# A change to a kernel

A Trainium2 kernel in Tile. Each change is traced through the code before it is run; then its result is given, and at the end why.

## The reference

~~~python
import math
import jax, jax.numpy as jnp
from jax import lax
import numpy as np
D_MODEL = 2048
BATCH = 1
SEQ = 1024
DEPTH = 1
N_MIXERS = 3
HEAD_DIM = 64
N_HEADS = D_MODEL // HEAD_DIM
BRANCH = N_HEADS * HEAD_DIM
N_KV_A = N_HEADS // 8
KV_A = N_KV_A * HEAD_DIM
WINDOW = 128
BLOCK = 128
NORM_EPS = 1e-6
NEG = -1e30
A_COLS = BRANCH + 2 * KV_A + BRANCH
B_COLS = 4 * BRANCH
C_COLS = 4 * BRANCH + N_HEADS
kernel_name = "hybrid_swa_stickbreak_fox_trunk"
def _n_layers_of(kind):
    return sum(1 for i in range(DEPTH) if i % N_MIXERS == kind)
def _alibi_slopes(n):
    return jnp.asarray(2.0 ** (-8.0 * np.arange(1, n + 1, dtype=np.float32) / n), dtype=jnp.float32)
def rmsnorm(x, g):
    xf = x.astype(jnp.float32)
    r = lax.rsqrt(jnp.mean(xf * xf, axis=-1, keepdims=True) + NORM_EPS)
    return (xf * r * g.astype(jnp.float32)).astype(x.dtype)
def swa_sink_mixer(h, w_in, sinks):
    B, S, _ = h.shape
    nb = S // BLOCK
    G = N_HEADS // N_KV_A
    q, k, v, z = jnp.split(h @ w_in, [BRANCH, BRANCH + KV_A, BRANCH + 2 * KV_A], axis=-1)
    q = q.reshape(B, nb, BLOCK, N_KV_A, G, HEAD_DIM).astype(jnp.float32)
    k = k.reshape(B, nb, BLOCK, N_KV_A, HEAD_DIM).astype(jnp.float32)
    v = v.reshape(B, nb, BLOCK, N_KV_A, HEAD_DIM).astype(jnp.float32)
    def band(a):
        prev = jnp.concatenate([jnp.zeros_like(a[:, :1]), a[:, :-1]], axis=1)
        return jnp.concatenate([prev, a], axis=2)
    kb, vb = band(k), band(v)
    scores = jnp.einsum('bnqhgd,bnkhd->bnhgqk', q, kb) * (HEAD_DIM ** -0.5)
    qi = jnp.arange(BLOCK)[:, None]
    kj = jnp.arange(2 * BLOCK)[None, :]
    dist = (qi + BLOCK - kj).astype(jnp.float32)
    s_pos = jnp.arange(nb)[:, None, None] * BLOCK - BLOCK + kj[None]
    valid = (dist >= 0) & (dist < WINDOW) & (s_pos >= 0)
    slopes = _alibi_slopes(N_HEADS).reshape(N_KV_A, G)
    scores = scores - slopes[:, :, None, None] * dist
    scores = jnp.where(valid[None, :, None, None], scores, NEG)
    sink = sinks.astype(jnp.float32).reshape(N_KV_A, G)
    sink_col = jnp.broadcast_to(sink[None, None, :, :, None, None], scores.shape[:-1] + (1,))
    p = jax.nn.softmax(jnp.concatenate([scores, sink_col], axis=-1), axis=-1)[..., :-1]
    o = jnp.einsum('bnhgqk,bnkhd->bnqhgd', p, vb).reshape(B, S, BRANCH)
    return o, z
def stick_breaking_mixer(h, w_in):
    B, S, _ = h.shape
    nb = S // BLOCK
    q, k, v, z = jnp.split(h @ w_in, 4, axis=-1)
    q = q.reshape(B, nb, BLOCK, N_HEADS, HEAD_DIM).transpose(1, 0, 3, 2, 4).astype(jnp.float32)
    k = k.reshape(B, S, N_HEADS, HEAD_DIM).astype(jnp.float32)
    v = v.reshape(B, S, N_HEADS, HEAD_DIM).astype(jnp.float32)
    s_pos = jnp.arange(S)
    scale = HEAD_DIM ** -0.5
    def block(args):
        qb, n = args
        t_pos = n * BLOCK + jnp.arange(BLOCK)
        logits = jnp.einsum('bhqd,bshd->bhqs', qb, k) * scale
        before = s_pos[None, :] < t_pos[:, None]
        log_fail = jnp.where(before, jax.nn.log_sigmoid(-logits), 0.0)
        incl = lax.cumsum(log_fail, axis=3, reverse=True)
        suffix = jnp.concatenate([incl[..., 1:], jnp.zeros_like(incl[..., :1])], axis=-1)
        a = jnp.where(before, jnp.exp(jax.nn.log_sigmoid(logits) + suffix), 0.0)
        return jnp.einsum('bhqs,bshd->bqhd', a, v)
    o = lax.map(block, (q, jnp.arange(nb)))
    o = o.transpose(1, 0, 2, 3, 4).reshape(B, S, BRANCH)
    return o, z
def forgetting_mixer(h, w_in, b_f):
    B, S, _ = h.shape
    nb = S // BLOCK
    q, k, v, z, f_logit = jnp.split(h @ w_in, [BRANCH, 2 * BRANCH, 3 * BRANCH, 4 * BRANCH], axis=-1)
    log_f = jax.nn.log_sigmoid(f_logit.astype(jnp.float32) + b_f.astype(jnp.float32))
    cum = lax.cumsum(log_f, axis=1).transpose(0, 2, 1)
    q = q.reshape(B, nb, BLOCK, N_HEADS, HEAD_DIM).transpose(1, 0, 3, 2, 4).astype(jnp.float32)
    cq = cum.reshape(B, N_HEADS, nb, BLOCK).transpose(2, 0, 1, 3)
    k = k.reshape(B, S, N_HEADS, HEAD_DIM).astype(jnp.float32)
    v = v.reshape(B, S, N_HEADS, HEAD_DIM).astype(jnp.float32)
    s_pos = jnp.arange(S)
    scale = HEAD_DIM ** -0.5
    def block(args):
        qb, cqb, n = args
        t_pos = n * BLOCK + jnp.arange(BLOCK)
        logits = jnp.einsum('bhqd,bshd->bhqs', qb, k) * scale + cqb[..., :, None] - cum[:, :, None, :]
        causal = s_pos[None, :] <= t_pos[:, None]
        p = jax.nn.softmax(jnp.where(causal, logits, NEG), axis=-1)
        return jnp.einsum('bhqs,bshd->bqhd', p, v)
    o = lax.map(block, (q, cq, jnp.arange(nb)))
    o = o.transpose(1, 0, 2, 3, 4).reshape(B, S, BRANCH)
    return o, z
def setup_inputs(seed: int = 0) -> dict:
    key = jax.random.key(seed)
    ks = jax.random.split(key, 12)
    n_a, n_b, n_c = _n_layers_of(0), _n_layers_of(1), _n_layers_of(2)
    f32 = jnp.float32
    nrm = jax.random.normal
    return {
        "x": nrm(ks[0], (BATCH, SEQ, D_MODEL), f32),
        "g_pre": 1.0 + 0.02 * nrm(ks[1], (DEPTH, D_MODEL), f32),
        "g_post": 1.0 + 0.02 * nrm(ks[2], (DEPTH, D_MODEL), f32),
        "w_in_a": nrm(ks[3], (n_a, D_MODEL, A_COLS), f32) * D_MODEL ** -0.5,
        "w_out_a": nrm(ks[4], (n_a, BRANCH, D_MODEL), f32) * BRANCH ** -0.5,
        "sinks_a": 0.5 * nrm(ks[5], (n_a, N_HEADS), f32),
        "w_in_b": nrm(ks[6], (n_b, D_MODEL, B_COLS), f32) * D_MODEL ** -0.5,
        "w_out_b": nrm(ks[7], (n_b, BRANCH, D_MODEL), f32) * BRANCH ** -0.5,
        "w_in_c": nrm(ks[8], (n_c, D_MODEL, C_COLS), f32) * D_MODEL ** -0.5,
        "b_f_c": 1.0 + 5.0 * jax.random.uniform(ks[9], (n_c, N_HEADS), f32),
        "w_out_c": nrm(ks[10], (n_c, BRANCH, D_MODEL), f32) * BRANCH ** -0.5,
    }
def reference(x, g_pre, g_post, w_in_a, w_out_a, sinks_a, w_in_b, w_out_b, w_in_c, b_f_c, w_out_c):
    for i in range(DEPTH):
        kind, j = i % N_MIXERS, i // N_MIXERS
        h = rmsnorm(x, g_pre[i])
        if kind == 0:
            o, z = swa_sink_mixer(h, w_in_a[j], sinks_a[j])
            w_out = w_out_a[j]
        elif kind == 1:
            o, z = stick_breaking_mixer(h, w_in_b[j])
            w_out = w_out_b[j]
        else:
            o, z = forgetting_mixer(h, w_in_c[j], b_f_c[j])
            w_out = w_out_c[j]
        y = (o.astype(z.dtype) * jax.nn.silu(z)) @ w_out
        x = x + rmsnorm(y, g_post[i])
    return x
_drawn_inputs = setup_inputs
def setup_inputs(seed=0):
    import zlib
    import numpy as np
    out = dict(_drawn_inputs(seed))
    spreads = {}
    factors = {}
    for name, (base, spread) in spreads.items():
        noise = np.random.default_rng([zlib.crc32(name.encode()), seed]).standard_normal(out[name].shape)
        drawn = base * np.exp(spread * noise) if base else spread * noise
        out[name] = __import__('jax').numpy.asarray(drawn.astype(out[name].dtype))
    for name, factor in factors.items():
        out[name] = (out[name] * factor).astype(out[name].dtype)
    return out
~~~

## The kernel

This version passes the check below. Parts that the changes do not touch are left out, as marked.

~~~python
from contextlib import ExitStack
import numpy as np
import concourse.bass as bass
import concourse.tile as tile
from concourse import mybir
from concourse.masks import make_identity
from concourse._compat import with_exitstack
F32 = mybir.dt.float32
F32R = mybir.dt.float32r
BF16 = mybir.dt.bfloat16
I32 = mybir.dt.int32
U32 = mybir.dt.uint32
AF = mybir.ActivationFunctionType
ALU = mybir.AluOpType
AX = mybir.AxisListType
P = 128
D = 2048
SEQ = 1024
HALF = 512
NB = HALF // P
KC = D // P
NH = 32
HD = 64
NKV = 4
NPAIR = NH // 2
COL_K = D
COL_V = D + NKV * HD
COL_Z = D + 2 * NKV * HD
EPS = 1e-6
NEG8 = -8e30
SLOPES = [float(s) for s in 2.0 ** (-8.0 * np.arange(1, NH + 1, dtype=np.float32) / NH)]
RAW_BUFS = 4
SPLIT_BUFS = 3
# ... lines 34 to 39 stand in the diff
    tc: tile.TileContext,
    x: bass.AP,
    g_pre: bass.AP,
    g_post: bass.AP,
    w_in: bass.AP,
    w_out: bass.AP,
    sinks: bass.AP,
    out: bass.AP,
):
    nc = tc.nc
    xf = x.rearrange("b s d -> (b s) d")
    of = out.rearrange("b s d -> (b s) d")
    w1 = w_in.rearrange("o k c -> (o k) c")
    w2 = w_out.rearrange("o k c -> (o k) c")
    const = ctx.enter_context(tc.tile_pool(name="const", bufs=1))
    kvp = ctx.enter_context(tc.tile_pool(name="kvp", bufs=1))
    hp = ctx.enter_context(tc.tile_pool(name="hp", bufs=1))
    up = ctx.enter_context(tc.tile_pool(name="up", bufs=1))
    gp = ctx.enter_context(tc.tile_pool(name="gp", bufs=RAW_BUFS))
    sm = ctx.enter_context(tc.tile_pool(name="sm", bufs=4))
    dram = ctx.enter_context(tc.tile_pool(name="dram", bufs=1, space=bass.MemoryType.DRAM))
    ps = ctx.enter_context(tc.tile_pool(name="ps", bufs=2, space=bass.MemoryType.PSUM))
    grow = const.tile([KC, P], F32, name="grow")
    nc.sync.dma_start(grow, g_pre.rearrange("o (k p) -> (o k) p", p=P))
    ident = const.tile([P, P], F32, name="ident")
    make_identity(nc, ident)
    setup = tc.tile_pool(name="setup", bufs=1)
# ... lines 67 to 69 left out
    nc.gpsimd.affine_select(
        out=maskf, in_=maskf, pattern=[[1, P]], compare_op=ALU.is_gt, fill=0.0, base=0, channel_multiplier=-1
    )
    mask = const.tile([P, P], U32, name="mask")
    nc.vector.tensor_copy(mask, maskf)
    disti = stp.tile([P, P], I32, name="disti")
    nc.gpsimd.iota(disti, pattern=[[-1, P]], base=0, channel_multiplier=1)
    distb = const.tile([P, P], F32, name="distb")
    nc.vector.tensor_copy(distb, disti)
    nc.vector.scalar_tensor_tensor(distb, maskf, float(P), distb, op0=ALU.mult, op1=ALU.add)
    nc.vector.tensor_scalar(distb, distb, -8.0, None, op0=ALU.mult)
    setup.__exit__(None, None, None)
    neg8 = const.tile([P, 1], F32, name="neg8")
    nc.vector.memset(neg8, NEG8)
    mhalf = const.tile([P, 1], F32, name="mhalf")
    nc.vector.memset(mhalf, -0.5)
    sink8 = const.tile([P, NH], F32, name="sink8")
    ssp = const.tile([P, 2, NB, 4], F32, name="ssp")
    r2 = const.tile([P, 2, NB], F32, name="r2")
    ssx = const.tile([P, NB, 4], F32, name="ssx")
    rcol = const.tile([P, NB], F32, name="rcol")
    rrow = const.tile([P, HALF], F32, name="rrow")
# ... lines 92 to 98 stand in the diff
        v = sm.tile([P, n], F32, tag="rs_v", name="rs_v")
        nc.vector.tensor_scalar(v, ss, 1.0 / D, rest, op0=ALU.mult, op1=ALU.add)
        r0 = sm.tile([P, n], F32, tag="rs_r", name="rs_r")
        nc.gpsimd.tensor_tensor(r0, v, mhalf.broadcast_to([P, n]) if n > 1 else mhalf, op=ALU.pow)
        w = sm.tile([P, n], F32, tag="rs_w", name="rs_w")
        nc.vector.scalar_tensor_tensor(w, r0, -0.5, r0, op0=ALU.mult, op1=ALU.mult)
        nc.vector.tensor_tensor(w, w, v, op=ALU.mult)
        nc.vector.scalar_tensor_tensor(dst, w, 1.5, r0, op0=ALU.add, op1=ALU.mult)
    def src_in(col, g):
        return w1[g * 512 : (g + 1) * 512, col : col + P].rearrange("(k p) c -> p k c", p=P)
    def src_v(g):
        return w1[g * 256 : (g + 1) * 256, COL_V : COL_V + 256].rearrange("(k p) c -> p k c", p=P)
    def src_out(c, k):
        return w2[k * P : (k + 1) * P, c * 512 : (c + 1) * 512]
    stream = []
    for g in range(8):
        stream.append((src_v(g), 2, "v0"))
    for half in range(2):
        if half:
            for g in range(8):
                stream.append((src_v(g), 2, "v"))
# ... lines 120 to 127 stand in the diff
            for k in range(KC):
                stream.append((src_out(c, k), 1, "out"))
# ... lines 130 to 136 stand in the diff
        while state["dma"] < min(limit, len(stream)):
            i = state["dma"]
            src, nk, _ = stream[i]
            raw = gp.tile([P, 512], F32, tag="raw", name="raw")
            nc.sync.dma_start(raw.rearrange("p (k c) -> p k c", k=nk) if nk > 1 else raw, src)
            raws[i] = raw
            state["dma"] += 1
    def pump_split(limit):
        while state["split"] < min(limit, len(stream)):
            i = state["split"]
            pump_dma(i + 1)
            raw = raws.pop(i)
            kind = stream[i][2]
            if isinstance(kind, int):
                hi, lo = wl[0][:, kind, :], wl[1][:, kind, :]
            else:
                hi = gp.tile([P, 512], F32R, tag="g_hi", name="g_hi", bufs=SPLIT_BUFS)
                lo = gp.tile([P, 512], F32R, tag="g_lo", name="g_lo", bufs=SPLIT_BUFS)
            nc.scalar.copy(hi, raw)
            nc.vector.tensor_tensor(lo, raw, hi.bitcast(F32), op=ALU.subtract)
            splits[i] = (hi, lo)
            state["split"] += 1
    def next_granule(look_split=LOOK_SPLIT, look_dma=LOOK_DMA):
        while isinstance(stream[state["use"]][2], int):
            state["use"] += 1
        i = state["use"]
        state["use"] += 1
        pump_split(i + 1 + look_split)
        pump_dma(i + 1 + look_dma)
        return splits.pop(i)
# ... lines 167 to 173 stand in the diff
        nc.scalar.activation(h[0][:, k, :], pt, AF.Copy, scale=gcol[:, k : k + 1])
        nc.vector.scalar_tensor_tensor(
            h[1][:, k, :], pt, gcol[:, k : k + 1], h[0][:, k, :].bitcast(F32), op0=ALU.mult, op1=ALU.subtract
        )
    def x_square(xs, c, junks, pin=lambda i: i):
        for b in range(NB):
            acc = ssx[:, b, c : c + 1]
            if b < 2:
                pin(nc.scalar.activation(junks[0], xs[:, b, :], AF.Square, accum_out=acc))
            else:
                pin(
                    nc.vector.tensor_tensor_reduce(
                        out=junks[1], in0=xs[:, b, :], in1=xs[:, b, :], scale=1.0, scalar=0.0,
                        op0=ALU.mult, op1=ALU.add, accum_out=acc,
                    )
                )
    def x_scales():
        ms = sm.tile([P, NB], F32, tag="ms", name="ms")
# ... lines 192 to 198 stand in the diff
    def broadcast_row(dst, row):
# ... lines 200 to 211 stand in the diff
        pk3 = k32.rearrange("p (b j) -> p b j", j=P)
        for i in range(2):
            kv = 2 * t + i
            src = pk3[i * HD : (i + 1) * HD]
            o = (1 - i) * HD
            a = i * HD
            kh = k_hi[a : a + HD, kv, 1:5, :]
            nc.scalar.copy(kh, src)
            nc.vector.tensor_copy(k_hi[o : o + HD, kv, 1:5, :], kh.bitcast(F32))
            nc.vector.tensor_tensor(k_lo[a : a + HD, kv, 1:5, :], src, kh.bitcast(F32), op=ALU.subtract)
            nc.vector.tensor_copy(k_lo[o : o + HD, kv, 1:5, :], k_lo[a : a + HD, kv, 1:5, :].bitcast(F32))
    def passes(gr, h):
        return ((gr[0], h[0]), (gr[1], h[0]), (gr[0], h[1]))
    def in_slot(acc, h, g, fresh, done):
        gr = next_granule()
        for i in range(4):
            k = g * 4 + i
            for j, (w, hh) in enumerate(passes(gr, h)):
                nc.tensor.matmul(
                    acc,
                    lhsT=w[:, i * P : (i + 1) * P],
                    rhs=hh[:, k, :],
# ... lines 234 to 245 stand in the diff
                else:
                    nc.tensor.matmul(
                        s_ps[:, hh, :],
                        lhsT=q,
                        rhs=kt[:, kv, b : b + 2, :].rearrange("p b j -> p (b j)"),
                        start=j == 0,
                        stop=j == 1,
                    )
        m3 = mask.unsqueeze(1).broadcast_to([P, 2, P])
        if first:
# ... lines 256 to 262 stand in the diff
            h = 2 * p + hh
# ... lines 264 to 270 stand in the diff
                op1=ALU.max,
                accum_out=m[:, hh : hh + 1],
            )
        nm = sm.tile([P, 2], F32, tag="nm", name="nm")
        nc.vector.tensor_scalar(nm, m, -0.125, None, op0=ALU.mult)
        den = sm.tile([P, 2], F32, tag="den", name="den")
        for hh in range(2):
            nc.scalar.activation(
                t[:, hh, :], t[:, hh, :], AF.Exp, bias=nm[:, hh : hh + 1], scale=0.125, accum_out=den[:, hh : hh + 1]
            )
        rec = sm.tile([P, 2], F32, tag="rec", name="rec")
# ... lines 282 to 396 stand in the diff
    def y_scale(half, b):
        ss = sm.tile([P, 1], F32, tag="ss", name="ss")
        nc.vector.tensor_reduce(ss, ssp[:, half, b, :], axis=AX.X, op=ALU.add)
        rsqrt(r2[:, half, b : b + 1], ss)
    def finalize(pool, b, c):
        rows, cols = slice(b * P, (b + 1) * P), slice(c * 512, (c + 1) * 512)
        yt = pool.tile([P, 512], F32, tag="xt1", name="fin_y", bufs=4)
        xt = pool.tile([P, 512], F32, tag="xt1", name="fin_x", bufs=4)
        nc.sync.dma_start(yt, y_dram[rows, cols])
        nc.sync.dma_start(xt, xf[rows, cols])
        def finish():
            nc.vector.scalar_tensor_tensor(yt, yt, r2[:, 0, b : b + 1], xt, op0=ALU.mult, op1=ALU.add)
# ... lines 409 to 420 stand in the diff
                    start=k == 0 and j == 0 and b % 2 == 0,
# ... lines 422 to 440 stand in the diff
        nc.vector.tensor_copy(gcol, gps)
        x_cols(2, 4)
        pump_dma(2)
        x_cols(4, 6)
        pump_split(1)
        pump_dma(3)
        pvs = v_accs()
        def x_piece(k):
            x_transpose(xall[:, :, k * P : (k + 1) * P], k, h0)
        x_piece(0)
        x_piece(1)
        x_cols(6, 8)
        nc.sync.dma_start(sink8, sinks.broadcast_to([P, NH]))
        nc.gpsimd.tensor_scalar(sink8, sink8, 8.0, None, op0=ALU.mult)
        for k in range(KC):
            if k % 2 == 0:
                gr = next_granule(1, 3)
                if k + 8 < KC:
                    x_cols(k + 8, k + 10)
            v_slot(pvs, h0, k, gr)
            if k + 2 < KC:
                x_piece(k + 2)
            if k == KC - 3:
                for c in range(3):
                    x_square(xall[:, :, c * 512 : (c + 1) * 512], c, junks, tc.keep_in_program_order)
            if k == KC - 1:
                x_square(xall[:, :, 3 * 512 :], 3, junks, tc.keep_in_program_order)
        x_scales()
        for b in range(NB):
# ... lines 470 to 491 stand in the diff
        hp.tile([P, KC, HALF], F32R, tag="hl", name="h_lo1"),
    )
    with tc.tile_pool(name="out0", bufs=1) as op:
        junks = [op.tile([P, 512], BF16, name=f"junk1{i}") for i in range(2)]
        xts = {}
        def prep_load(c):
            xts[c] = op.tile([P, NB, 512], F32, tag="xt", name="xt", bufs=1)
            nc.sync.dma_start(xts[c], x_src(1, c * 512, (c + 1) * 512))
        def chunk_load(k):
            xb = op.tile([P, HALF], F32, tag="xb", name="xb", bufs=2)
            for a in range(4):
                d0 = k * P + 32 * a
                nc.sync.dma_start(
                    xb[32 * a : 32 * a + 32, :].rearrange("j (c i) -> j c i", i=32),
                    xf[HALF:SEQ, d0 : d0 + 32].rearrange("(c j) i -> j c i", j=32),
                )
            xts["b", k] = xb
        def chunk_split(k):
            xt = op.tile([P, HALF], F32, tag="xtr", name="xtr", bufs=1)
            nc.vector.transpose(xt, xts.pop(("b", k)))
            nc.scalar.activation(h1[0][:, k, :], xt, AF.Copy, scale=gcol[:, k : k + 1])
            nc.vector.scalar_tensor_tensor(
# ... lines 514 to 533 stand in the diff
                y_evac(accs[b], 0, b, c, yg, gpo, junks[0])
                nc.sync.dma_start(y_dram[b * P : (b + 1) * P, c * 512 : (c + 1) * 512], yg)
    assert not events, sorted(events)
    pvs = v_accs()
    for k in range(KC):
        if k % 2 == 0:
            gr = next_granule()
        v_slot(pvs, h1, k, gr)
# ... lines 542 to 560 stand in the diff
    wl += (
        hp.tile([P, KC, 512], F32R, tag="hh", name="wl_hi"),
        hp.tile([P, KC, 512], F32R, tag="hl", name="wl_lo"),
    )
    with tc.tile_pool(name="out1", bufs=1) as op:
# ... lines 566 to 587 stand in the diff
        pump_split(len(stream))
        assert not events, sorted(events)
        gpo = op.tile([P, 512], F32, tag="gpo", name="gpo1", bufs=2)
        broadcast_row(gpo, g_post[:, 3 * 512 : 4 * 512])
        part = op.tile([P, NB], F32, name="part")
        nc.vector.tensor_reduce(part, ssp[:, 1, :, 0:3], axis=AX.X, op=ALU.add)
# ... lines 594 to 609 stand in the diff
                    )
            nc.scalar.activation(junk, acc, AF.Square, accum_out=ssp[:, 1, b, 3:4])
            rsqrt(r2[:, 1, b : b + 1], ssp[:, 1, b, 3:4], part[:, b : b + 1])
            nc.vector.tensor_tensor(yts[b][:, 3 * 512 :], acc, gpo, op=ALU.mult)
            for c in range(4):
                sl = slice(c * 512, (c + 1) * 512)
                nc.vector.scalar_tensor_tensor(
                    yts[b][:, sl], yts[b][:, sl], r2[:, 1, b : b + 1], xt[c], op0=ALU.mult, op1=ALU.add
                )
                nc.sync.dma_start(of[blk * P : (blk + 1) * P, sl], yts[b][:, sl])
_INS = ["x", "g_pre", "g_post", "w_in_a", "w_out_a", "sinks_a"]
def kernel(**inputs):
    import concourse.bacc as bacc
    from concourse.bass_utils import run_bass_kernel_spmd
    nc = bacc.Bacc("TRN2", target_bir_lowering=False, num_devices=1)
    arrays, args = {}, []
    for name in _INS:
        a = np.ascontiguousarray(inputs[name])
        arrays[f"in_{name}"] = a
        args.append(nc.dram_tensor(f"in_{name}", a.shape, mybir.dt.from_np(a.dtype), kind="ExternalInput").ap())
    args.append(nc.dram_tensor("out_0", (1, SEQ, D), F32, kind="ExternalOutput").ap())
# ... lines 631 to 634 left out
~~~

## The check

Each version is built for the chip and then run in the instruction-level simulator with its race detector on. The run must end, and the outputs must be finite and agree with the reference within bounds. A version can fail by a data race, a semaphore race, a deadlock, NaN or inf, wrong values, a read of memory that it has not written, or a refusal by the build. The simulator fills memory that was never written with NaN and refuses most reads of bytes that still belong to an earlier tile. Tile gives a tile its slot at its first write; tiles of one tag take their slots in the order in which the code first writes them, while other ready work may be reordered; a deadlock over slots is found when the kernel is built. The race detector takes semaphore waits and drains, with what follows from them, as order. Queue order serves between TensorE's matmuls and transposes, except in the row-tile case below; on another engine it does not order a compute instruction's write after an earlier compute instruction's read, whatever the distance. It also counts as data races, when nothing orders them, two engines on one PSUM bank and 32-partition quadrant, reads included; two matmuls from different row tiles of one tiling mode into one bank and quadrant; and two Pool instructions in which different Q7 cores both read or both write the same 16 partitions, the cores being counted from each operand's start partition. A wait on an engine's compute instruction covers its earlier compute instructions. Most reads of SBUF or PSUM bytes last written under another tensor's name are refused, padding included.

## Change 1, to the kernel above

~~~diff
--- before.py
+++ after.py
@@ -34,6 +34,8 @@
 LOOK_SPLIT = 2
 LOOK_DMA = 5
 WARM = 10
+F_BUFS = 1
+SPILL = 12
 @with_exitstack
 def tile_swa_layer(
     ctx: ExitStack,
@@ -92,7 +94,9 @@
     gcol = const.tile([P, KC], F32, name="gcol")
     k_hi = kvp.tile([P, NKV, 5, P], F32R, tag="kh", name="k_hi")
     k_lo = kvp.tile([P, NKV, 5, P], F32R, tag="kl", name="k_lo")
-    v_hl = kvp.tile([P, 5, NKV, P], F32R, tag="v", name="v_hl")
+    v_x = kvp.tile([P, 6, NKV, P], F32R, tag="v", name="v_x")
+    nc.gpsimd.memset(v_x[0:HD, 0, :, :].bitcast(F32), 0.0)
+    nc.gpsimd.memset(v_x[HD:P, 1, :, :].bitcast(F32), 0.0)
     y_dram = dram.tile([HALF, D], F32, name="y_dram")
     def rsqrt(dst, ss, rest=EPS):
         n = dst.shape[1]
@@ -120,8 +124,8 @@
         for t in range(2):
             for g in range(4):
                 stream.append((src_in(COL_K + t * P, g), 4, "k"))
-        for p in range(NPAIR):
-            for col in (p * P, COL_Z + p * P):
+        for p in range(0, NPAIR, 2):
+            for col in (p * P, (p + 1) * P, COL_Z + p * P, COL_Z + (p + 1) * P):
                 for g in range(4):
                     stream.append((src_in(col, g), 4, "in"))
         for c in range(3 if half else 4):
@@ -130,7 +134,7 @@
                 if half and c and k % 2:
                     kl = 8 * (c - 1) + k // 2
                     stream.append((src_out(3, kl), 1, kl))
-    state = {"dma": 0, "split": 0, "use": 0}
+    state = {"dma": 0, "split": 0, "use": 0, "part": 0, "take": 0}
     raws, splits = {}, {}
     wl = []
     def pump_dma(limit):
@@ -167,7 +171,7 @@
     def x_src(half, c0, c1):
         return xf[half * HALF : (half + 1) * HALF, c0:c1].rearrange("(b p) c -> p b c", p=P)
     def x_transpose(xs, k, h):
-        pt = ps.tile([P, NB, P], F32, tag="pt", name="pt_x")
+        pt = ps.tile([P, NB, P], F32, tag="pt" if k % 2 else "o", name="pt_x", bufs=1)
         for b in range(NB):
             nc.tensor.transpose(pt[:, b, :], xs[:, b, :], ident)
         pt = pt.rearrange("p b t -> p (b t)")
@@ -192,7 +196,7 @@
         nc.vector.tensor_reduce(ms, ssx, axis=AX.X, op=ALU.add)
         rsqrt(rcol, ms)
     def x_row():
-        pt = ps.tile([P, NB, P], F32, tag="pt", name="pt_r")
+        pt = ps.tile([P, NB, P], F32, tag="pt", name="pt_r", bufs=1)
         for b in range(NB):
             nc.tensor.transpose(pt[:, b, :], rcol[:, b : b + 1].broadcast_to([P, P]), ident)
         nc.scalar.copy(rrow, pt.rearrange("p b t -> p (b t)"))
@@ -200,12 +204,21 @@
         nc.sync.dma_start(dst, row.broadcast_to([P, dst.shape[1]]))
     def v_evac(pv, b):
         src = pv.rearrange("p (k d) -> p k d", d=HD)
-        r = rcol[:, b : b + 1]
-        vh = v_hl[:, b + 1, :, 0:HD]
-        nc.scalar.activation(vh, src, AF.Copy, scale=r)
-        nc.vector.scalar_tensor_tensor(
-            v_hl[:, b + 1, :, HD:P], src, r, vh.bitcast(F32), op0=ALU.mult, op1=ALU.subtract
-        )
+        for lo, idx in ((0, b + 1), (HD, b + 2)):
+            rows = slice(lo, lo + HD)
+            r = rcol[rows, b : b + 1]
+            vh = v_x[rows, idx, :, 0:HD]
+            nc.scalar.activation(vh, src[rows], AF.Copy, scale=r)
+            nc.vector.scalar_tensor_tensor(
+                v_x[rows, idx, :, HD:P], src[rows], r, vh.bitcast(F32), op0=ALU.mult, op1=ALU.subtract
+            )
+    def v_twice(pool, kv):
+        y = pool.tile([P, 2, NB, P], F32R, tag="vy", name="v_y", bufs=1)
+        for i, rows, idx in ((0, slice(0, HD), 0), (1, slice(HD, P), 2)):
+            src = v_x[rows, idx : idx + NB, kv, :].bitcast(F32)
+            nc.gpsimd.tensor_copy(y[0:HD, i], src)
+            nc.gpsimd.tensor_copy(y[HD:P, i], src)
+        return y
     def k_evac(pk, t):
         k32 = gp.tile([P, 512], F32, tag="tmp", name="k32", bufs=1)
         nc.vector.tensor_tensor(k32, pk, rrow, op=ALU.mult)
@@ -234,12 +247,13 @@
                     start=fresh and i == 0 and j == 0,
                     stop=done and i == 3 and j == 2,
                 )
-    def att_scores(a, half, p, b):
+    def att_scores(a, half, e, b):
+        p = a["p0"] + e
         kv = p // 4
         first = half == 0 and b == 0
-        s_ps = ps.tile([P, 2, 2 * P], F32, tag="s", name="s_ps")
+        s_ps = ps.tile([P, 2, 2 * P], F32, tag="s", name="s_ps", bufs=2)
         for hh in range(2):
-            q = a["q"][hh][:, b * P : (b + 1) * P]
+            q = a["q", e][hh][:, b * P : (b + 1) * P]
             for j, kt in enumerate((k_hi, k_lo)):
                 if first:
                     nc.tensor.matmul(s_ps[:, hh, P:], lhsT=q, rhs=kt[:, kv, 1, :], start=j == 0, stop=j == 1)
@@ -256,7 +270,7 @@
             nc.vector.copy_predicated(s_ps[:, :, P:], m3, neg8.unsqueeze(2).broadcast_to([P, 2, P]))
         else:
             nc.vector.copy_predicated(s_ps[:, :, P:], m3, s_ps[:, :, 0:P])
-        t = a["pool"].tile([P, 2, P + 1], F32, tag="t", name="t", bufs=3)
+        t = a["pool"].tile([P, 2, P + 1], F32, tag="t", name="t", bufs=4)
         nc.gpsimd.tensor_copy(t[:, :, P : P + 1], sink8[:, 2 * p : 2 * p + 2].unsqueeze(2))
         m = sm.tile([P, 2], F32, tag="m", name="m")
         for hh in range(2):
@@ -264,7 +278,7 @@
             nc.vector.tensor_tensor_reduce(
                 out=t[:, hh, 0:P],
                 in0=s_ps[:, hh, P:],
-                in1=a["bias"][:, hh, :],
+                in1=a["bias", e][:, hh, :],
                 scale=1.0,
                 scalar=sink8[:, h : h + 1],
                 op0=ALU.add,
@@ -282,115 +296,150 @@
         nc.vector.reciprocal(rec, den)
         for hh in range(2):
             nc.vector.tensor_scalar(t[:, hh, 0:P], t[:, hh, 0:P], rec[:, hh : hh + 1], 0.5, op0=ALU.mult, op1=ALU.mult)
-        a["t"][b] = t
-    def att_transpose(a, half, p, b):
-        first = half == 0 and b == 0
-        t = a["t"].pop(b)
-        pt = ps.tile([P, 2, P], F32, tag="pt", name="pt_p")
-        for hh in range(2):
-            nc.tensor.transpose(pt[:, hh, :], t[:, hh, 0:P], ident)
+        a["t", e, b] = t
+    def att_transpose(a, half, b):
         pool = a["pool"]
-        ph = pool.tile([P, 2, P], F32R, tag="ph", name="ph", bufs=2)
-        pl = pool.tile([P, 2, P], F32R, tag="pl", name="pl", bufs=2)
-        phc = pool.tile([P, 2, P], F32R, tag="phc", name="phc", bufs=2)
-        plc = pool.tile([P, 2, P], F32R, tag="plc", name="plc", bufs=2)
-        nc.scalar.copy(ph, pt)
-        nc.vector.tensor_tensor(pl, pt, ph.bitcast(F32), op=ALU.subtract)
-        for src, dst in ((ph, phc), (pl, plc)):
+        pt = ps.tile([P, 2, 4, HD], F32, tag="pt", name="pt_p", bufs=1)
+        for e in range(2):
+            t = a.pop(("t", e, b))
+            for hh in range(2):
+                nc.tensor.transpose(pt[:, :, 2 * e + hh, :], t[:, hh, 0:P], ident)
+        f = pool.tile([P, 2, 2, 4, HD], F32R, tag="f", name="f", bufs=F_BUFS)
+        g = pool.tile([P, 2, 4, HD], F32R, tag="g", name="g", bufs=F_BUFS)
+        nc.scalar.copy(f[:, 0], pt)
+        nc.vector.tensor_tensor(f[:, 1], pt, f[:, 0].bitcast(F32), op=ALU.subtract)
+        low, high = slice(0, HD), slice(HD, P)
+        for sec, rows, keep in ((0, low, False), (1, high, True)):
+            for hl, dst in ((0, rows), (1, high if sec == 0 else low)):
+                nc.gpsimd.affine_select(
+                    out=g[dst, sec], in_=f[rows, hl, sec].bitcast(F32),
+                    pattern=[[0, 4], [1 if keep else -1, HD]],
+                    compare_op=ALU.is_ge if keep else ALU.is_gt,
+                    fill=0.0, base=0, channel_multiplier=-1 if keep else 1,
+                )
             nc.gpsimd.affine_select(
-                out=dst, in_=src.bitcast(F32), pattern=[[0, 2], [1, P]], compare_op=ALU.is_ge,
-                fill=0.0, base=0, channel_multiplier=-1,
-            )
-            if not first:
-                nc.gpsimd.affine_select(
-                    out=src, in_=src.bitcast(F32), pattern=[[0, 2], [-1, P]], compare_op=ALU.is_gt,
-                    fill=0.0, base=0, channel_multiplier=1,
-                )
-        a["p"][b] = (ph, pl, phc, plc)
-    def att_values(a, half, p, b):
-        kv = p // 4
-        first = half == 0 and b == 0
-        ph, pl, phc, plc = a["p"].pop(b)
-        o_ps = ps.tile([P, 2, P], F32, tag="o", name="o_ps")
-        todo = [(phc, b + 1), (plc, b + 1)]
-        if not first:
-            todo += [(ph, b), (pl, b)]
-        for i, (pp, slot) in enumerate(todo):
-            nc.tensor.matmul(
-                o_ps.rearrange("p h q -> p (h q)"),
-                lhsT=v_hl[:, slot, kv, :],
-                rhs=pp.rearrange("p h q -> p (h q)"),
-                start=i == 0,
-                stop=i == len(todo) - 1,
-            )
-        oc = a["pool"].tile([P, P], F32, tag="oc", name="oc", bufs=2)
-        nc.scalar.copy(oc[0:HD, :], o_ps[HD:P, 0, :])
-        nc.scalar.copy(oc[HD:P, :], o_ps[0:HD, 1, :])
-        s = a["s"]
+                out=f[rows, :, sec], in_=f[rows, :, sec].bitcast(F32),
+                pattern=[[0, 2], [0, 4], [-1 if keep else 1, HD]],
+                compare_op=ALU.is_gt if keep else ALU.is_ge,
+                fill=0.0, base=0, channel_multiplier=1 if keep else -1,
+            )
+        a["f", b] = (f, g)
+    def att_values(a, half, b):
+        p0 = a["p0"]
+        kv = p0 // 4
+        pool = a["pool"]
+        f, g = a.pop(("f", b))
+        y = a["y"]
+        o_ps = ps.tile([P, 4, 2, HD], F32, tag="o", name="o_ps", bufs=1)
+        flat = o_ps.rearrange("p a h i -> p (a h i)")
+        for hl in range(2):
+            mm = nc.tensor.matmul(
+                flat, lhsT=v_x[:, b + 1, kv, :], rhs=f[:, hl].rearrange("p s h i -> p (s h i)"),
+                start=hl == 0, stop=False, skip_group_check=True,
+            )
+            if hl:
+                tc.keep_in_program_order(mm)
+        for sec in range(2):
+            tc.keep_in_program_order(
+                nc.tensor.matmul(
+                    flat[:, sec * 256 : (sec + 1) * 256], lhsT=y[:, sec, b, :],
+                    rhs=g[:, sec].rearrange("p h i -> p (h i)"), start=False, stop=True, skip_group_check=True,
+                )
+            )
+        oc = pool.tile([P, 4, HD], F32, tag="oc", name="oc", bufs=1)
+        s = pool.tile([P, 2, 2, HD], F32, tag="sb", name="s_o", bufs=2)
+        s4 = s.rearrange("p s e i -> p (s e) i")
+        nc.scalar.copy(oc[0:HD], o_ps[HD:P, :, 0, :])
+        nc.scalar.copy(oc[HD:P], o_ps[0:HD, :, 1, :])
+        nc.vector.tensor_tensor(s4[0:HD], o_ps[0:HD, :, 0, :], oc[0:HD], op=ALU.add)
+        nc.vector.tensor_tensor(s4[HD:P], o_ps[HD:P, :, 1, :], oc[HD:P], op=ALU.add)
         sl = slice(b * P, (b + 1) * P)
-        nc.vector.tensor_tensor(s[0:HD, sl], o_ps[0:HD, 0, :], oc[0:HD, :], op=ALU.add)
-        nc.vector.tensor_tensor(s[HD:P, sl], o_ps[HD:P, 1, :], oc[HD:P, :], op=ALU.add)
-        if b == NB - 1:
-            u_hi, u_lo = a["u"]
-            nc.vector.tensor_tensor(s, s, a["z"], op=ALU.mult)
-            nc.scalar.copy(u_hi[:, p, :], s)
-            nc.vector.tensor_tensor(u_lo[:, p, :], s, u_hi[:, p, :].bitcast(F32), op=ALU.subtract)
+        for e in range(2):
+            nc.vector.tensor_tensor(
+                a["u"][:, p0 + e, sl].rearrange("p (s i) -> p s i", i=HD),
+                s[:, :, e, :],
+                a["z", e][:, sl].rearrange("p (s i) -> p s i", i=HD),
+                op=ALU.mult,
+            )
     events = {}
     def at(slot, fn):
         events.setdefault(slot, []).append(fn)
     def run_events(slot):
         for fn in events.pop(slot, []):
             fn()
-    def in_phase(half, h, u, pool, base):
-        for p in range(NPAIR):
-            a = {"pool": pool, "t": {}, "p": {}, "u": u}
-            s0 = base + 8 * p
-            acc = ps.tile([P, HALF], F32, tag="acc", name="acc_q")
-            for g in range(4):
-                in_slot(acc, h, g, g == 0, g == 3)
-                if g == 3:
-                    qa = pool.tile([P, HALF], F32R, tag="qa", name="qa", bufs=1)
-                    qb = pool.tile([P, HALF], F32R, tag="qb", name="qb", bufs=1)
-                    q32 = gp.tile([P, HALF], F32, tag="tmp", name="q32", bufs=1)
-                    nc.vector.tensor_tensor(q32, acc, rrow, op=ALU.mult)
-                    nc.scalar.copy(qa[0:HD, :], q32[0:HD, :])
-                    nc.scalar.copy(qb[HD:P, :], q32[HD:P, :])
-                    nc.vector.tensor_tensor(qa[HD:P, :], q32[0:HD, :], qa[0:HD, :].bitcast(F32), op=ALU.subtract)
-                    nc.vector.tensor_tensor(qb[0:HD, :], q32[HD:P, :], qb[HD:P, :].bitcast(F32), op=ALU.subtract)
-                    a["q"] = (qa, qb)
-                    bias = pool.tile([P, 2, P], F32, tag="bias", name="bias", bufs=2)
-                    for hh in range(2):
-                        nc.vector.tensor_scalar(bias[:, hh, :], distb, SLOPES[2 * p + hh], None, op0=ALU.mult)
-                    a["bias"] = bias
-                run_events(s0 + g)
-            a["s"] = pool.tile([P, HALF], F32, tag="sbuf", name="s_o", bufs=1)
+    def q_evac(a, e, acc):
+        pool, p = a["pool"], a["p0"] + e
+        qa = pool.tile([P, HALF], F32R, tag="qa", name="qa", bufs=2)
+        qb = pool.tile([P, HALF], F32R, tag="qb", name="qb", bufs=2)
+        q32 = gp.tile([P, HALF], F32, tag="tmp", name="q32", bufs=1)
+        nc.vector.tensor_tensor(q32, acc, rrow, op=ALU.mult)
+        nc.scalar.copy(qa[0:HD, :], q32[0:HD, :])
+        nc.scalar.copy(qb[HD:P, :], q32[HD:P, :])
+        nc.vector.tensor_tensor(qa[HD:P, :], q32[0:HD, :], qa[0:HD, :].bitcast(F32), op=ALU.subtract)
+        nc.vector.tensor_tensor(qb[0:HD, :], q32[HD:P, :], qb[HD:P, :].bitcast(F32), op=ALU.subtract)
+        a["q", e] = (qa, qb)
+        bias = pool.tile([P, 2, P], F32, tag="bias", name="bias", bufs=2)
+        for hh in range(2):
+            nc.vector.tensor_scalar(bias[:, hh, :], distb, SLOPES[2 * p + hh], None, op0=ALU.mult)
+        a["bias", e] = bias
+    def z_evac(a, e, acc):
+        z = a["pool"].tile([P, HALF], F32, tag="z", name="z", bufs=2)
+        th = gp.tile([P, HALF], F32, tag="tmp", name="th", bufs=1)
+        nc.vector.tensor_tensor(z, acc, rrow, op=ALU.mult)
+        nc.scalar.activation(th, z, AF.Tanh, scale=0.5)
+        nc.vector.scalar_tensor_tensor(z, th, 1.0, z, op0=ALU.add, op1=ALU.mult)
+        a["z", e] = z
+    def in_phase(half, h, u, pool):
+        y = None
+        for i in range(NPAIR // 2):
+            s0 = 16 * i
+            a = {"pool": pool, "p0": 2 * i, "u": u}
+            if i % 2 == 0:
+                y = {}
+                at(s0 + 12, lambda y=y, kv=i // 2: y.update(t=v_twice(pool, kv)))
             for b in range(NB):
-                at(s0 + 7 + b, lambda a=a, p=p, b=b: att_transpose(a, half, p, b))
-                at(s0 + 9 + b, lambda a=a, p=p, b=b: att_values(a, half, p, b))
-                at(s0 + 4 + b, lambda a=a, p=p, b=b: att_scores(a, half, p, b))
-            acc = ps.tile([P, HALF], F32, tag="acc", name="acc_z")
-            for g in range(4):
-                in_slot(acc, h, g, g == 0, g == 3)
-                if g == 3:
-                    z = pool.tile([P, HALF], F32, tag="z", name="z", bufs=1)
-                    th = gp.tile([P, HALF], F32, tag="tmp", name="th", bufs=1)
-                    nc.vector.tensor_tensor(z, acc, rrow, op=ALU.mult)
-                    nc.scalar.activation(th, z, AF.Tanh, scale=0.5)
-                    nc.vector.scalar_tensor_tensor(z, th, 1.0, z, op0=ALU.add, op1=ALU.mult)
-                    a["z"] = z
-                run_events(s0 + 4 + g)
-    def out_slot(accs, u, k, fresh, done):
+                at(s0 + 11 + 4 * b, lambda a=a, b=b: att_transpose(a, half, b))
+                at(s0 + 15 + 4 * b, lambda a=a, b=b, y=y: (a.update(y=y["t"]), att_values(a, half, b)))
+                for e in range(2):
+                    at(s0 + 6 + 2 * e + 4 * b, lambda a=a, e=e, b=b: att_scores(a, half, e, b))
+            for j, evac in enumerate((q_evac, q_evac, z_evac, z_evac)):
+                acc = ps.tile([P, HALF], F32, tag="acc", name="acc_i", bufs=4)
+                for g in range(4):
+                    in_slot(acc, h, g, g == 0, g == 3)
+                    if g == 3 and j != 2:
+                        evac(a, j % 2, acc)
+                    run_events(s0 + 4 * j + g)
+                    if g == 3 and j == 2:
+                        evac(a, j % 2, acc)
+    parts, pieces = [], {}
+    def pump_parts(limit):
+        while state["part"] < min(limit, len(parts)):
+            i = state["part"]
+            src, cols = parts[i]()
+            hi = gp.tile([P, 512], F32R, tag="u_hi", name="u_hi", bufs=SPLIT_BUFS)
+            lo = gp.tile([P, 512], F32R, tag="u_lo", name="u_lo", bufs=SPLIT_BUFS)
+            hi_v, lo_v = (x.rearrange("p (k t) -> p k t", t=cols) if cols < 512 else x for x in (hi, lo))
+            nc.scalar.copy(hi_v, src)
+            nc.vector.tensor_tensor(lo_v, src, hi_v.bitcast(F32), op=ALU.subtract)
+            pieces[i] = (hi, lo)
+            state["part"] += 1
+    def next_part():
+        i = state["take"]
+        state["take"] += 1
+        pump_parts(i + 1 + LOOK_SPLIT)
+        return pieces.pop(i)
+    def out_slot(accs, k, fresh, done):
         gr = next_granule()
+        u = next_part()
         for b in range(NB):
             for j, (w, uu) in enumerate(passes(gr, u)):
                 nc.tensor.matmul(
                     accs[b],
-                    lhsT=uu[:, k, b * P : (b + 1) * P],
+                    lhsT=uu[:, b * P : (b + 1) * P],
                     rhs=w,
                     start=fresh and j == 0,
                     stop=done and j == 2,
                 )
-    ACC_TAGS = [("acc", "s", "acc", "s"), ("o", "o", "acc", "s"), ("acc", "s", "o", "o"), ("acc", "s", "acc", "s")]
     def y_evac(acc, half, b, c, yg, gpost, junk):
         nc.scalar.activation(junk, acc, AF.Square, accum_out=ssp[:, half, b, c : c + 1])
         nc.vector.tensor_tensor(yg, acc, gpost, op=ALU.mult)
@@ -409,12 +458,12 @@
             nc.sync.dma_start(of[rows, cols], yt)
         return finish
     def v_accs():
-        return [ps.tile([P, 2, 256], F32, tag="o", name="acc_v") for _ in range(2)]
+        return [ps.tile([P, 2, 256], F32, tag="acc", name="acc_v", bufs=4) for _ in range(2)]
     def v_slot(pvs, h, k, gr):
         i = k % 2
         for b in range(NB):
             for j, (w, hh) in enumerate(passes(gr, h)):
-                nc.tensor.matmul(
+                mm = nc.tensor.matmul(
                     pvs[b // 2][:, b % 2, :],
                     lhsT=hh[:, k, b * P : (b + 1) * P],
                     rhs=w[:, i * 256 : (i + 1) * 256],
@@ -422,19 +471,21 @@
                     stop=k == KC - 1 and j == 2,
                     skip_group_check=True,
                 )
+                if k == 0 and b % 2:
+                    tc.keep_in_program_order(mm)
     h_hi = hp.tile([P, KC, HALF], F32R, tag="hh", name="h_hi0")
     h_lo = hp.tile([P, KC, HALF], F32R, tag="hl", name="h_lo0")
     h0 = (h_hi, h_lo)
-    xall = up.tile([P, NB, D], F32, tag="uh", name="xall")
+    xall = up.tile([P, NB, D], F32, tag="u", name="xall")
     def x_cols(k0, k1):
         nc.sync.dma_start(xall[:, :, k0 * P : k1 * P], x_src(0, k0 * P, k1 * P))
     with tc.tile_pool(name="pro", bufs=1) as pro:
         junks = [pro.tile([P, 512], BF16, name=f"junk{i}") for i in range(2)]
-        gps = ps.tile([P, KC], F32, tag="s", name="gps")
+        gps = ps.tile([P, KC], F32, tag="s", name="gps", bufs=2)
         x_cols(0, 1)
         pump_dma(1)
         x_cols(1, 2)
-        warm = ps.tile([P, NB, P], F32, tag="pt", name="warm")
+        warm = ps.tile([P, NB, P], F32, tag="pt", name="warm", bufs=1)
         for i in range(WARM):
             nc.tensor.transpose(warm[:, i % NB, :], ident, ident)
         nc.tensor.transpose(gps, grow, ident[:KC, :KC])
@@ -470,22 +521,25 @@
             v_evac(pvs[b // 2][:, b % 2, :], b)
     def k_phase(h):
         for t in range(2):
-            acc = ps.tile([P, HALF], F32, tag="acc", name="acc_k")
+            acc = ps.tile([P, HALF], F32, tag="acc", name="acc_k", bufs=4)
             for g in range(4):
                 in_slot(acc, h, g, g == 0, g == 3)
                 if t == 0 and g == 0:
                     x_row()
             k_evac(acc, t)
     k_phase(h0)
-    u_hi = up.tile([P, KC, HALF], F32R, tag="uh", name="u_hi0")
-    u_lo = up.tile([P, KC, HALF], F32R, tag="ul", name="u_lo0")
-    u0 = (u_hi, u_lo)
-    SPILL = 6
+    def new_u(n):
+        u = up.tile([P, KC, HALF], F32, tag="u", name=f"u{n}")
+        return u
+    def out_accs():
+        return [ps.tile([P, 512], F32, tag="acc", name="acc_o", bufs=4) for _ in range(NB)]
+    u0 = new_u(0)
+    parts += [lambda k=k: (u0[:, k, :], 512) for c in range(4) for k in range(KC)]
     with tc.tile_pool(name="att0", bufs=1) as att:
-        in_phase(0, h0, u0, att, 0)
-        accs = [ps.tile([P, 512], F32, tag=ACC_TAGS[0][b], name="acc_o") for b in range(NB)]
+        in_phase(0, h0, u0, att)
+        accs = out_accs()
         for k in range(SPILL):
-            out_slot(accs, u0, k, k == 0, False)
+            out_slot(accs, k, k == 0, False)
             run_events(128 + k)
     h1 = (
         hp.tile([P, KC, HALF], F32R, tag="hh", name="h_hi1"),
@@ -514,20 +568,20 @@
                 h1[1][:, k, :], xt, gcol[:, k : k + 1], h1[0][:, k, :].bitcast(F32), op0=ALU.mult, op1=ALU.subtract
             )
         for c in range(4):
-            s0 = 134 + 13 * c
+            s0 = 140 + 12 * c
             at(s0, lambda c=c: prep_load(c))
             at(s0 + 5, lambda c=c: x_square(xts[c], c, junks))
         for k in range(KC):
-            at(135 + 3 * k, lambda k=k: chunk_load(k))
-            at(139 + 3 * k, lambda k=k: chunk_split(k))
-        at(188, x_scales)
+            at(140 + 3 * k, lambda k=k: chunk_load(k))
+            at(144 + 3 * k, lambda k=k: chunk_split(k))
+        at(190, x_scales)
         for c in range(4):
             if c:
-                accs = [ps.tile([P, 512], F32, tag=ACC_TAGS[c][b], name="acc_o") for b in range(NB)]
+                accs = out_accs()
             gpo = op.tile([P, 512], F32, tag="gpo", name="gpo", bufs=1)
             broadcast_row(gpo, g_post[:, c * 512 : (c + 1) * 512])
             for k in range(SPILL if c == 0 else 0, KC):
-                out_slot(accs, u0, k, k == 0, k == KC - 1)
+                out_slot(accs, k, k == 0, k == KC - 1)
                 run_events(128 + 16 * c + k)
             for b in range(NB):
                 yg = op.tile([P, 512], F32, tag="yg", name="yg", bufs=2)
@@ -542,19 +596,19 @@
         if k == 3:
             nc.gpsimd.tensor_copy(k_hi[:, :, 0, :], k_hi[:, :, 4, :].bitcast(F32))
             nc.gpsimd.tensor_copy(k_lo[:, :, 0, :], k_lo[:, :, 4, :].bitcast(F32))
-            nc.gpsimd.tensor_copy(v_hl[:, 0, :, :], v_hl[:, 4, :, :].bitcast(F32))
+            nc.gpsimd.tensor_copy(v_x[0:HD, 0, :, :], v_x[0:HD, 4, :, :].bitcast(F32))
+            nc.gpsimd.tensor_copy(v_x[HD:P, 1, :, :], v_x[HD:P, 5, :, :].bitcast(F32))
     for b in range(NB):
         v_evac(pvs[b // 2][:, b % 2, :], b)
     k_phase(h1)
-    u1 = (
-        up.tile([P, KC, HALF], F32R, tag="uh", name="u_hi1"),
-        up.tile([P, KC, HALF], F32R, tag="ul", name="u_lo1"),
-    )
+    u1 = new_u(1)
+    parts += [lambda k=k: (u1[:, k, :], 512) for c in range(3) for k in range(KC)]
+    parts += [lambda b=b, j=j: (u1[:, 4 * j : 4 * j + 4, b * P : (b + 1) * P], P) for b in range(NB) for j in range(4)]
     with tc.tile_pool(name="att1", bufs=1) as att:
-        in_phase(1, h1, u1, att, 0)
-        accs = [ps.tile([P, 512], F32, tag=ACC_TAGS[0][b], name="acc_o") for b in range(NB)]
+        in_phase(1, h1, u1, att)
+        accs = out_accs()
         for k in range(SPILL):
-            out_slot(accs, u1, k, k == 0, False)
+            out_slot(accs, k, k == 0, False)
             run_events(128 + k)
     assert not events, sorted(events)
     yts = [kvp.tile([P, D], F32, tag=t, name="y1") for t in ("kh", "kl", "v")]
@@ -566,22 +620,22 @@
         junk = op.tile([P, 512], BF16, name="junk2")
         yts.append(op.tile([P, D], F32, name="y13"))
         for b in range(NB):
-            at(136, lambda b=b: y_scale(0, b))
+            at(141, lambda b=b: y_scale(0, b))
         fins = {}
         def fin_start(b, c):
             fins[(b, c)] = finalize(op, b, c)
         for b in range(NB):
             for c in range(4):
-                s0 = 138 + 2 * (4 * b + c)
+                s0 = 142 + 2 * (4 * b + c)
                 at(s0, lambda b=b, c=c: fin_start(b, c))
                 at(s0 + 3, lambda b=b, c=c: fins.pop((b, c))())
         for c in range(3):
             if c:
-                accs = [ps.tile([P, 512], F32, tag=ACC_TAGS[c][b], name="acc_o") for b in range(NB)]
+                accs = out_accs()
             gpo = op.tile([P, 512], F32, tag="gpo", name="gpo1", bufs=2)
             broadcast_row(gpo, g_post[:, c * 512 : (c + 1) * 512])
             for k in range(SPILL if c == 0 else 0, KC):
-                out_slot(accs, u1, k, k == 0, k == KC - 1)
+                out_slot(accs, k, k == 0, k == KC - 1)
                 run_events(128 + 16 * c + k)
             for b in range(NB):
                 y_evac(accs[b], 1, b, c, yts[b][:, c * 512 : (c + 1) * 512], gpo, junk)
@@ -594,16 +648,19 @@
         nc.vector.tensor_scalar(part, part, 1.0 / D, EPS, op0=ALU.mult, op1=ALU.add)
         for b in range(NB):
             blk = NB + b
-            acc = ps.tile([P, 512], F32, tag="acc", name="acc_l")
+            acc = ps.tile([P, 512], F32, tag="acc", name="acc_l", bufs=4)
             xt = []
             for c in range(4):
                 xt.append(op.tile([P, 512], F32, tag="xt1", name="xt1", bufs=4))
                 nc.sync.dma_start(xt[c], xf[blk * P : (blk + 1) * P, c * 512 : (c + 1) * 512])
             for k in range(KC):
-                for j, (w, uu) in enumerate(passes(wl, u1)):
+                i = k % 4
+                if i == 0:
+                    u = next_part()
+                for j, (w, uu) in enumerate(passes(wl, u)):
                     nc.tensor.matmul(
                         acc,
-                        lhsT=uu[:, k, b * P : (b + 1) * P],
+                        lhsT=uu[:, i * P : (i + 1) * P],
                         rhs=w[:, k, :],
                         start=k == 0 and j == 0,
                         stop=k == KC - 1 and j == 2,
~~~

### Trace

**Step 1. Hunks in order.**
- Constants: `F_BUFS = 1`, `SPILL = 12` (was 6).
- `v_hl` becomes `v_x` [P,6,NKV,P], with two Pool memsets.
- Stream order goes from pair to pair-of-pairs (q, q, z, z).
- `state` gains `part`, `take`.
- PSUM tags get explicit bufs: `pt` 1, `o` 1, `s` 2, `acc` 4. `x_transpose` alternates `o`/`pt`.
- `v_evac` writes split halves; `v_twice` builds `y`.
- Scores are keyed by `e`, `t` has 4 bufs.
- `att_transpose`/`att_values` are rewritten with `f`, `g`, `o_ps`.
- `q_evac`, `z_evac` and a new event schedule appear.
- `u` is one F32 tile; `pump_parts` splits it into `u_hi`/`u_lo`.
- `v_accs` moves to `acc`, with pinned matmuls.
- Event slots shift; the half-1 carry is two copies; the last column block takes pieces.

**Step 2. PSUM room.** 1+1+2+4 = 8 banks. `s_ps` is 2·256·4 = 2048 B; `o_ps` is 4·2·64·4 = 2048 B; `pt_p` is 2048 B. Each fits one bank. Full.

**Step 3. SBUF.** `u` drops from 64 KiB to 32 KiB. Added: `u_hi`/`u_lo` 12 KiB, `v_x` 2 KiB, and roughly 9 KiB in the attention pool (`f` 4, `g` 2, `y` 4, extra `q` 4, `z` 2, `t` 1, against 8 for the old `ph` family). The net is a fall.

**Step 4. Is every byte of `v_x` written before a read?** `v_evac` puts block b's keys 0–63 at `v_x[0:64, b+1]` and keys 64–127 at `v_x[64:128, b+2]`. Low rows hold indices 1..4, high rows 2..5; the memsets fill low 0 and high 1. Never written: low 5, high 0. The main matmul reads `v_x[:, b+1]`, indices 1..4, all rows written. `v_twice` reads low 0..3 and high 2..5. Nothing unwritten is touched. In half 1 the copies take low 4 to low 0 and high 5 to high 1, which are block 3's halves, before `v_evac` overwrites them.

**Step 5. Is the algebra of the triangles right?** Column j of `t` is current when j ≤ q, previous when j > q. `pt[:, sec, 2e+hh, i]` has q = 64·sec+i. `v_x[:, b+1]` gives current low and previous high.
- sec 0, low rows: `f` keeps i−p ≥ 0 (current); high rows always have j > q, so previous. Matches.
- sec 1, low rows are always current; high rows keep p−i > 0 (previous). Matches.
- `g` sec 0 keeps p−i > 0, multiplied by `y[:, 0, b]` = low index b = block b−1 low. `g` sec 1 keeps i−p ≥ 0, multiplied by high index b+2 = block b high.

`g` carries the hi part on `rows` and the lo part on the other half; `y` repeats the same V on both halves, so the contraction over 128 rows sums hi and lo. All four quarters of `g` are written. This rests on the partition counter starting at the operand's first partition for the 64..127 slices; the printed lines do not define it, and it agrees with cores being counted from each operand's start.

**Step 6. `first` block.** At half 0, b = 0, masked scores get `neg8`, whose exponentials vanish, and previous V is the memset zero. No NaN meets it.

**Step 7. Output columns.** Flat column is sec·256+head·64+i; as [4,2,HD] that gives a = 2·sec+e, h = hh. `s4` is (s e). The product with `z` uses `s[:, :, e, :]` against (s i). Consistent. Hi and lo V rows are added through `oc`; each Vector add has one PSUM input and one SBUF input.

**Step 8. Accumulation bits.** The `hl == 0` matmul has `start` over all 512 columns; the rest add. They overlap it, so Tile orders them, and three are pinned. In `v_slot` at k = 0, odd b shares a bank with the even b's start on disjoint columns; those odd matmuls are pinned. The Trainium skill's PSUM page allows start on the first group only, with disjoint columns, provided the issue order holds. The pin supplies that.

**Step 9. Event order, group i = 0, s0 = 0.**
- q at slots 3 and 7, evacuated before events; scores e=0 at 6, 10, 14, 18, e=1 at 8, 12, 16, 20.
- Next group's q arrives at 19 and 23, after last uses 18 and 20. Two bufs suffice.
- Transposes at 11, 15, 19, 23; values at 15, 19, 23, 27. In slot 15 values(0) was registered before transpose(1), so `f`, single-buffered, is read before its successor is written. Slot 27: the old group's values(3) was registered before the new transpose(0).
- `z` e=0 of the next group at slot 27 comes after events, because `j == 2` evacuates after `run_events`. The old `z` is last read there. The e=1 `z` at 15 precedes values(0).
- `t`: at most 3 live of 4.
- `y`: rebuilt at s0+12; the last old use is at s0+11, the first new use s0+15.

No slot cycle appears.

**Step 10. Does the spill read `u` too early?** Group 7 has s0 = 112; its values fall at 127, 131, 135, 139. At k = 11 `pump_parts(14)` reads chunks up to 13, group 6, finished at 123. Event 139 runs after that. k = 12 then reads chunk 14. Exactly in time.

**Step 11. Part counts.** Half 0 has 64 parts; the limit clips at 64 because half 1's are appended later. Half 1: 48, then 16 pieces in (b, j) order, as the last loop takes them. Live pieces: three, matching `SPLIT_BUFS`; a fourth reuses one whose matmuls are already written.

**Step 12. Leftover events.** Half 0: the last split is 144+45 = 189, `x_scales` 190, maximum slot 191. Half 1: `fin` ends at 142+30+3 = 175 = 128+47. All three asserts hold. Attention events end by 139, before their pool closes. At k = 11 lookahead reaches granule 13 of chunk 0, so no integer kind is met before `wl` exists.

**Step 13. Pool cores.** Every Pool access to `v_x`, `y`, `f`, `g` is a 64-row slice starting at 0 or 64, so the same 16 partitions of one tile always fall to the same core. Read-then-overwrite of `f` is a dependency Tile tracks. Cross-half outputs leave the source reads on the same cores.

**Step 14. Legality.** The memsets write F32 views of an F32R tile that a matmul reads. Whether the builder objects is not shown; zero needs no rounding. `v_evac`'s Vector inputs in SBUF, `rcol[rows]` and `vh`, start in the same quadrant.

**Step 15. Weighing.** No certain fault was found. The riskiest new accesses are the single-buffered `f` (closed by the registration order of `att_values` and `att_transpose`) and the late `u` chunks (closed by event 139 running at k = 11, before k = 12 reads chunk 14). Residual doubt lies in the F32 memset and the partition counter of the offset selects. The forecast is a pass.

Verdict before the run: it passes the check (chance of passing: 75 in 100).

### Result

The version passed the check.

## Why change 1 passed

A near version gave wrong values:

~~~text
output 0 (1, 1024, 2048): relative error 8.362e-01 (under 2e-2 is asked for); farthest at (0, 584, 1121): -2.3867712020874023 for 4.056981086730957
~~~

From that version to this one:

~~~diff
--- before.py
+++ after.py
@@ -125,6 +125,6 @@
             for g in range(4):
                 stream.append((src_in(COL_K + t * P, g), 4, "k"))
-        for p in range(NPAIR):
-            for col in (p * P, COL_Z + p * P):
+        for p in range(0, NPAIR, 2):
+            for col in (p * P, (p + 1) * P, COL_Z + p * P, COL_Z + (p + 1) * P):
                 for g in range(4):
                     stream.append((src_in(col, g), 4, "in"))
@@ -407,7 +407,9 @@
                 for g in range(4):
                     in_slot(acc, h, g, g == 0, g == 3)
-                    if g == 3:
+                    if g == 3 and j != 2:
                         evac(a, j % 2, acc)
                     run_events(s0 + 4 * j + g)
+                    if g == 3 and j == 2:
+                        evac(a, j % 2, acc)
     parts, pieces = [], {}
     def pump_parts(limit):
~~~

It holds because weight order and use order agree. `next_granule` hands out granules strictly by `state["use"]`, with no label tying a granule to a projection. `in_phase` now consumes, per group, `(q_evac, q_evac, z_evac, z_evac)`, four granules each. The stream must therefore list `(p * P, (p + 1) * P, COL_Z + p * P, COL_Z + (p + 1) * P)`, and it does. This rule comes from the code.

The near version kept `for col in (p * P, COL_Z + p * P)`, that is q, z, q, z. In each group the second `q_evac` then got the z weights of the even pair, and the first `z_evac` got the q weights of the odd pair. Shapes, tile counts and dependencies stay legal, so the result is finite but wrong: relative error 8.362e-01, both halves affected alike by the code. The message names no instruction, but the swap accounts for it in full.

The other difference delays the z evacuation at `j == 2` until after `run_events`, so the old group's last `att_values` reads its `z` before the two-slot tag wraps. No run isolates what that prevents. The near version lacked it and still built and ended.

The trace in hindsight. The forecast was right. Steps 9 and 10 carried the forecast: the slot numbers, the late `evac` for `j == 2` and the exact fit of `SPILL = 12` all recount correctly. One gap remains: step 1 lists the new stream order, yet no later step sets it against the order in which `in_phase` takes granules, and that is where the near version broke. Step 5 rested on a guess about the partition counter of the 64-row offset selects, and step 14 on one about the F32 view memsets; the pass settles both for this build and simulator, not for a chip.

To carry over. When a change reorders the projections that take granules from an unlabelled prefetch stream, write the producer's column order beside the consumer's evacuation order for one whole group and match them entry by entry.
